# A change to a kernel

A Trainium2 kernel in raw Bass. Each change is traced through the code before it is run; then its result is given, and at the end why.

## The inputs

From the reference program:

~~~python
D_MODEL = 1024
BATCH = 1
SEQ = 512
DEPTH = 2
DEC_BATCH = 8
DEC_SEQ = 4
PAST_LEN = 1024
PAGE_SIZE = 128
N_MIXERS = 2
N_NSA = (DEPTH + 1) // 2
N_ML = DEPTH // 2
NSA_HEADS = 16
NSA_KV_HEADS = 4
NSA_HPG = NSA_HEADS // NSA_KV_HEADS
HEAD_DIM = D_MODEL // NSA_HEADS
CMP_LEN = 32
CMP_STRIDE = 16
CMP_HID = HEAD_DIM
SEL_BLK = 64
SEL_TOPK = 16
WINDOW = 512
Q_BLK = 128
FORCE_BONUS = 1e4
NSA_Q_W = NSA_HEADS * HEAD_DIM
NSA_KV_W = NSA_KV_HEADS * HEAD_DIM
NSA_IN = NSA_Q_W + 6 * NSA_KV_W + 3 * NSA_HEADS
ML_HEADS = 8
ML_DQK = D_MODEL // (2 * ML_HEADS)
ML_DV = D_MODEL // ML_HEADS
ML_CHUNK = 64
ML_QK_W = ML_HEADS * ML_DQK
ML_V_W = ML_HEADS * ML_DV
ML_IN = 2 * ML_QK_W + 2 * ML_V_W + 2 * ML_HEADS
D_FF = 4 * D_MODEL
CONV_W = 3
RMS_EPS = 1e-6
MASK_NEG = -1e30
kernel_name = "nsa_mlstm_hybrid_decode_step"
~~~

The reference program's inputs, by name, type and shape:

~~~text
x_prompt: float32 [1, 512, 1024]
x_sample: float32 [8, 4, 1024]
cache_nsa_kv: float32 [1, 80, 128, 4, 4, 64]
cache_nsa_win: float32 [1, 8, 512, 2, 4, 64]
state_mlstm_C: float32 [1, 8, 8, 128, 64]
state_mlstm_n: float32 [1, 8, 8, 64]
state_mlstm_m: float32 [1, 8, 8]
state_ffn_conv: float32 [2, 8, 2, 8192]
page_table: int32 [8, 8]
norm_g: float32 [2, 4, 1024]
w_nsa_in: float32 [1, 1024, 2608]
w_nsa_out: float32 [1, 1024, 1024]
w_cmp1: float32 [1, 2, 32, 64, 64]
w_cmp2: float32 [1, 2, 64, 64]
cmp_pos: float32 [1, 32, 2, 64]
w_ml_in: float32 [1, 1024, 3088]
b_ml_gate: float32 [1, 2, 8]
ml_head_norm: float32 [1, 1024]
w_ml_out: float32 [1, 1024, 1024]
w_ffn_up: float32 [2, 1024, 8192]
ffn_conv_w: float32 [2, 3, 8192]
ffn_conv_b: float32 [2, 8192]
w_ffn_down: float32 [2, 4096, 1024]
~~~

## The kernel

This version passes the check below. Parts that the changes do not touch are left out, as marked.

~~~python
from contextlib import ExitStack
import concourse.bass as bass
import numpy as np
from concourse import mybir
F32 = mybir.dt.float32
I32 = mybir.dt.int32
ALU = mybir.AluOpType
ACT = mybir.ActivationFunctionType
AX = mybir.AxisListType.X
P = 128
D = 1024
KT = D // P
SEQ = 512
NB, NS = 8, 4
SMP = NB * NS
T = SEQ + SMP
# ... lines 17 to 24 left out
HEADS, GROUPS, HPG, HD = 16, 4, 4, 64
ROWS = NS * HEADS
NCMP, NCMP_P = 63, 31
NSEL = 17
WIN = 512
MLH, DQK, DV = 8, 64, 128
TILES = [(i * P, P) for i in range(SEQ // P)] + [(SEQ, SMP)]
# ... lines 32 to 34 left out
def tables():
# ... lines 36 to 58 left out
    place = np.arange(NCMP)
# ... lines 60 to 144 left out
def trunk(nc, A, O, at, n_const):
    ctx = ExitStack()
    with ctx:
# ... lines 148 to 151 left out
        PS = ctx.enter_context(nc.psum_tensor("PS", [P, 8, 512], F32))
# ... lines 153 to 156 left out
        CONST = sb("CONST", n_const)
# ... lines 158 to 165 left out
        ones = sb("ones", P)
# ... lines 167 to 171 left out
        ARENA = 30900
        arena = sb("arena", ARENA)
        def const(name, dims=None, **kw):
            c, rows, n = at[name]
            ap = CONST[0:rows, c:c + n]
            return ap.rearrange(dims, **kw) if dims else ap
        ident = CONST[:, at["ident"][0]:at["ident"][0] + P]
        def area(start):
            place = [start]
# ... lines 181 to 193 left out
        QT = a(KT * T, "p (n t) -> p n t", n=KT)
# ... lines 195 to 200 left out
        BP = a(8)
# ... lines 202 to 212 left out
        ST = a(4 * 6, "p (s f g) -> p s f g", s=4, f=3)
# ... lines 214 to 246 left out
        YS4 = [[(0, quad(arena[:, u0_ + 16 * HALF:u0_ + 20 * HALF]))],
               [(0, quad(ring[:, SLOT:SLOT + 4 * HALF]))],
               [(0, quad(ring[:, SLOT + 4 * HALF:SLOT + 7 * HALF])),
                (3, quad(arena[:, free0 + 1536:free0 + 1536 + HALF]))],
               [(0, quad(arena[:, free0 + 1536 + HALF:free0 + 1536 + 3 * HALF])),
                (2, quad(CONST[:, P + 1536:P + 1536 + 2 * HALF]))]]
# ... lines 253 to 256 left out
        SI = arena[:, KT * T:KT * T + 1024].rearrange("p (t q) -> p t q", t=8)
        SO = [arena[:, c:c + 1152] for c in (16000, 32 * T)]
        XO = arena[:, 8704:8704 + 5 * D].rearrange("p (i c) -> p i c", i=5)
        YR = arena[:, 4352:4352 + 5 * D].rearrange("p (i c) -> p i c", i=5)
# ... lines 261 to 263 left out
        SELK = [ring[:, (2 + b) * 2048:(3 + b) * 2048].rearrange("p (g c) -> p g c", g=PAGES) for b in range(2)]
# ... lines 265 to 268 left out
        assert s_.place[0] <= 4 * KVW
# ... lines 270 to 279 left out
        SST, SE = s_(12), s_(60)
        GR = PTS[0:48, 0:2, :].rearrange("p s c -> p (s c)")[:, 0:T]
        PCN, AT = arena[:, g_at:g_at + 64], arena[:, g_at + 64:g_at + 64 + P]
        OP = CONST[:, P:P + 256]
        m_ = area(0)
        QM = m_(4 * T, "p (n t) -> p n t", n=4)
        KM = m_(4 * T, "p (n t) -> p n t", n=4)
        VA = m_(5 * MLH * (DV + 1), "p (i h v) -> p i h v", i=5, h=MLH)
        OS = m_(KT * T, "p (k t) -> p k t", k=KT)
        NUM = m_(2 * MLH * (DV + 1), "p (s c h v) -> p s c h v", s=2, c=4, h=2)
        KW = m_(5 * 512, "p (i h d) -> p i h d", i=5, h=MLH)
        r_at = m_.place[0]
        IG, LF, BB, MS_, R1, C1, WI, EM = (m_(T, rows=MLH) for _ in range(8))
        SQH = arena[0:SMP, r_at:r_at + 1024].rearrange("p (h v) -> p h v", h=MLH)
        KB = arena[0:SMP, r_at:r_at + 1024].rearrange("p (s b d) -> p s b d", s=2, b=NB)
# ... lines 295 to 300 stand in the diff
        TK = m_(160, "p (i q h) -> p i q h", i=5, q=4)
        DCB = m_(96, "p (h g) -> p h g", h=MLH)
        CS = m_(8 * (DV + 1), "p (n g v) -> p n g v", n=4, g=2)
        MST = m_(2 * 8 * 8, "p (s q h) -> p s q h", s=2, q=8)
        MSTS = m_(8 * 8, "p (q h) -> p q h", rows=SMP, q=8)
        MP, DC, GB, DCT = m_(12, rows=MLH), m_(12, rows=MLH), m_(2, rows=MLH), m_(8, rows=MLH)
        DD = m_(96, "p (h g) -> p h g", rows=MLH, h=MLH)
        CT0 = m_(MLH * 4 * (DV + 1), "p (h q v) -> p h q v", h=MLH, q=4)
        N0 = m_(512, "p (h d) -> p h d", rows=NB, h=MLH)
        NR = m_(P, rows=SMP)
        C0 = ring[:, 0:4096].rearrange("p (h b d) -> p h b d", h=MLH, b=NB)
        CO = KW[:, 0].rearrange("p (n g) d -> p n g d", g=2)
# ... lines 313 to 318 stand in the diff
        s_par, s_wg, s_w1, s_pt = sem("s_par"), sem("s_wg"), sem("s_w1l"), sem("s_pt")
        s_w = [sem(f"s_ring{i}") for i in range(RING)]
        s_cst, s_xp, s_xe = sem("s_cst"), sem("s_xp"), sem("s_xe")
        s_sq, s_ss, s_rt, s_nrm = sem("s_sq"), sem("s_ss"), sem("s_rt"), sem("s_nrm")
        s_sqz, s_sqx = sem("s_sqz"), sem("s_sqx")
        s_dc, s_gth = sem("s_dc"), sem("s_gth")
# ... lines 325 to 335 left out
        s_mst, s_gte, s_qke, s_ve, s_oe, s_lg, s_row = (
            sem(n) for n in ("s_mst", "s_gte", "s_qke", "s_ve", "s_oe", "s_lg", "s_row"))
        s_sqm, s_tkm, s_tkv, s_ktm, s_kwv, s_rd = (
            sem(n) for n in ("s_sqm", "s_tkm", "s_tkv", "s_ktm", "s_kwv", "s_rd"))
        s_c0, s_c0t, s_c0e, s_c0d, s_qx = (sem(n) for n in ("s_c0", "s_c0t", "s_c0e", "s_c0d", "s_qx"))
        s_ma, s_md1, s_mex, s_md2, s_sn, s_mi1, s_mit, s_md3, s_md4 = (
            sem(n) for n in ("s_ma", "s_md1", "s_mex", "s_md2", "s_sn", "s_mi1", "s_mit", "s_md3", "s_md4"))
# ... lines 343 to 381 left out
        def turn_engines(name):
            kind = name[0]
# ... lines 384 to 406 left out
        def turned(a_, bank):
            for g2 in range(2):
                for l2 in range(2):
                    dst = CT[64 * l2:64 * l2 + 64, a_ % 3].rearrange("p g c j -> p g (c j)")[:, g2:4:2, :]
                    src = PS[64 * g2:64 * g2 + 64, bank, l2:512:2]
                    yield g2, dst, src.rearrange("p (g x) -> p g x", g=2)
        def turned_pair(t, bank):
            for g2 in range(2):
                for l2 in range(2):
                    dst = CT[64 * l2:64 * l2 + 64, t % 3].rearrange("p g c j -> p g (c j)")[:, g2:4:2, :]
                    src = PS[64 * g2:64 * g2 + 64, bank, :].rearrange("p (g j l s) -> p l g j s", g=2, l=2, s=8)
# ... lines 418 to 420 left out
        def head_rows(p, gp, g2, bank):
            rows = slice(64 * g2, 64 * g2 + 64)
            src = PS[rows, bank, gp * P:(gp + 1) * P].rearrange("p (x g h) -> p g h x", g=4, h=HPG)
# ... lines 424 to 484 left out
        def nsa_pe(pe, out_part):
# ... lines 486 to 590 left out
            def turn_keys(n, b, q):
# ... lines 592 to 597 left out
                for j in range(4):
                    src = (SELK[b][:, 4 * (q % 2) + j, (q // 2) * P:(q // 2 + 1) * P] if q < 4
# ... lines 600 to 642 left out
            def peer_sums(p):
                pe.wait_ge(s_pcn, p + 1)
                mm(PS[0:NCMP, 7, P:2 * P], PCN[:, 0:NCMP], const("peers"), start=True, stop=True).then_inc(s_at, 1)
# ... lines 646 to 649 left out
            def turn_window(p):
# ... lines 651 to 659 left out
                tr(PS[0:NCMP, TURN_BANK[k], P:2 * P], SP_[:, 1600:1663], ident).then_inc(s_jp, 1)
            def turn_selected(p):
# ... lines 662 to 670 left out
                tr(PS[0:SMP, TURN_BANK[k], 0:P], SP_[:, 1024:1056], ident).then_inc(s_jp, 1)
# ... lines 672 to 768 left out
        def nsa_act(act):
            copy = nc.scalar.copy
            def gelu(e1):
                act.wait_ge(s_t2, e1 + 1)
                for c in range(2):
                    last = nc.scalar.activation(GL[0:HD, c, :, 0:NCMP], T2[0:HD, c, :, 0:NCMP], ACT.Gelu_apprx_tanh,
                                                bias=BP[0:HD, c:c + 1])
# ... lines 776 to 788 left out
            for p in range(NP + 2):
# ... lines 790 to 805 left out
                if p < NP:
# ... lines 807 to 819 left out
                    for g2 in range(2):
# ... lines 821 to 824 left out
                        nc.scalar.activation(PB[:, u % 6, 0:w], SB[:, u % 4, 0:w], ACT.Exp, scale=-1.0,
                                             bias=ST[:, p % 4, 0, g2:g2 + 1],
# ... lines 827 to 842 left out
            def exps(p, r, br):
                w, c0 = (NCMP, 1056, 544)[br], KC0[br]
                act.wait_ge(s_snm, 3 * p + r + 1)
                nc.scalar.activation(SP_[:, c0:c0 + w], SP_[:, c0:c0 + w], ACT.Exp, scale=-1.0,
                                     bias=SST[:, 4 * br:4 * br + 1],
# ... lines 848 to 857 left out
            def second_batch(n, heads_of):
# ... lines 859 to 872 left out
                for c in range(2):
                    last = nc.scalar.activation(GL[:, c, :, 0:NCMP], T2[:, c, :, 0:NCMP], ACT.Gelu_apprx_tanh,
                                                bias=BP[:, c:c + 1])
# ... lines 876 to 904 left out
        def nsa_dve(dve, chain):
# ... lines 906 to 932 left out
            def biased(p, heads=(0, 1)):
# ... lines 934 to 948 left out
                for g2 in heads:
# ... lines 950 to 954 left out
                    bias = const("negd")[:, (3 - i) * P:512]
# ... lines 956 to 958 left out
            def weighed(p):
# ... lines 960 to 975 left out
                for g2 in range(2):
                    u = 2 * p + g2
                    c = 24 * (n // 4) + 12 * g2 + 3 * (n % 4) + br
                    v.tensor_scalar(PB[:, u % 6, 0:w], PB[:, u % 6, 0:w], st[:, 2, g2:g2 + 1],
                                    G[:, i, c:c + 1], ALU.mult, ALU.mult).then_inc(s_sc, 1)
# ... lines 981 to 1021 left out
            def queries(p):
                if p >= 1:
                    dve.wait_ge(s_sqk, 3 * p)
                for gp in range(2):
                    for g2 in range(2):
# ... lines 1027 to 1029 left out
                        src = QT[rows, 4 * gp:4 * gp + 4, SEQ + 8 * p:SEQ + 8 * p + 8]
# ... lines 1031 to 1079 left out
            def share(p, r, br):
# ... lines 1081 to 1083 left out
                v.tensor_scalar(SP_[:, c0:c0 + w], SP_[:, c0:c0 + w], SST[:, 4 * br + 3:4 * br + 4],
                                GS[:, p, br:br + 1], ALU.mult, ALU.mult).then_inc(s_ssc, 1)
            def sample_front(p):
# ... lines 1087 to 1091 left out
                reduced(SP_[:, 1600:1663], PS[:, 7, 64:64 + NCMP], const("s_cmp"), -FLOOR, 0).then_inc(s_snm, 1)
                fc.link(v.memset(turn[0:1, 1:2], 0.0))
                reduced(SP_[:, 1568:1600], PS[:, 7, 32:64], new, SST[:, 8:9], 2).then_inc(s_snm, 1)
            def sample_shares(p):
# ... lines 1096 to 1098 left out
                v.tensor_scalar(PCN[:, 0:NCMP], SP_[:, 1600:1663], SST[:, 3:4], None, ALU.mult).then_inc(s_pcn, 1)
                dve.wait_ge(s_pcn, p + 1)
                v.tensor_scalar(SP_[:, 1600:1663], PCN[:, 0:NCMP], GS[:, p, 0:1], None, ALU.mult).then_inc(s_ssc, 1)
# ... lines 1102 to 1155 left out
        W129 = DV + 1
        INTER = [(0, 1, 2), (3, 4, 5), (6, 7)]
        OUT_ORDER = [0, 1, 6, 7, 2, 3, 4, 5]
        def out_slot(m):
            return W_MO + (0, 2, 3, 1)[m // 2]
        def turned_heads(k):
# ... lines 1162 to 1167 stand in the diff
            cols = lambda k: w_ml[:, :, k * 256:(k + 1) * 256]
            sp.wait_ge(s_mm, M_DN[0] + 16)
            with nc.allow_non_contiguous_dma(reason="80 gate biases and maxima change places"):
                sp.dma_start(GB, A["b_ml_gate"][0].rearrange("g h -> h g")).then_inc(s_mst, 16)
                sp.dma_start(MP[:, 4:12], A["state_mlstm_m"][0].rearrange("b h -> h b")).then_inc(s_mst, 16)
# ... lines 1173 to 1178 stand in the diff
            for q in range(4):
                sp.dma_start(NR[8 * q:8 * q + 8, :].rearrange("h (b d) -> h b d", b=2),
                             A["state_mlstm_n"][0, 2 * q:2 * q + 2].rearrange("b h d -> h b d")).then_inc(s_c0, 16)
            sp.dma_start(N0.rearrange("b h d -> b (h d)"), A["state_mlstm_n"][0].rearrange("b h d -> b (h d)"))\
# ... lines 1183 to 1190 stand in the diff
            sp.wait_ge(s_cso, 16 * (MLH + 1))
            load(W_MO + 2, outs(1))
            load(W_MO + 3, outs(2))
            sp.wait_ge(s_mm, M_MOG + 16)
            load(W_MO + 1, outs(3))
        def ml_pe(pe, x_sum, z_sum):
            mm, tr = nc.tensor.matmul, nc.tensor.transpose
            col = slice(SEQ, T)
            idn = ident[0:8, 0:8]
# ... lines 1200 to 1219 left out
            def token_columns():
                pe.wait_ge(s_qke, 16)
                pe.wait_ge(s_lg, 7)
                for i, (t0, rows) in enumerate(TILES):
                    for q, row in enumerate((WI, EM, LF, C1)):
                        tr(PS[0:rows, 4, 32 * i + 8 * q:32 * i + 8 * q + 8], row[:, t0:t0 + rows], idn)
                tr(PS[0:NB, 5, 128:136], DC[:, 4:12], idn)
                pe.wait_ge(s_cst2, 1)
                mm(PS[:, 5, 0:96], ones[0:MLH, :], DD.rearrange("p h g -> p (h g)"), start=True, stop=True)\
                    .then_inc(s_tkm, 1)
            def turn_keys(i):
                t0, rows = TILES[i]
                if i >= 2:
                    pe.wait_ge(s_kwv, i - 1)
                for n in range(4):
                    last = tr(PS[0:rows, 6 + i % 2, n * P:(n + 1) * P], KM[:, n, t0:t0 + rows], ident)
                last.then_inc(s_ktm, 1)
            pe.wait_ge(s_gte, 4)
            for m in range(10):
                pr, i = divmod(m, 5)
# ... lines 1240 to 1245 left out
                t0, rows = TILES[i]
                r0 = k0 % RING
                for k in range(KT):
                    if i < 4:
                        last = mm(PS[0:rows, m % 4, :], HT[:, k, t0:t0 + rows], R[:, r0:r0 + 2, k, :],
# ... lines 1251 to 1256 left out
                last.then_inc(s_mm, 1)
                if m == 3:
                    token_columns()
                elif 4 <= m <= 8:
                    turn_keys(m - 4)
# ... lines 1262 to 1285 stand in the diff
                if u % 4 == 0:
                    pe.wait_ge(s_w[k0 % RING], loaded(k0))
                if u >= 2:
                    pe.wait_ge(s_oe, u - 1)
                else:
                    pe.wait_ge(s_tkv, 1)
# ... lines 1292 to 1295 left out
            def intra(u):
                n, c = divmod(u, 4)
                pe.wait_ge(s_md2, scored(u))
                if u:
                    pe.wait_ge(s_md3, u)
                for h2 in range(2):
                    last = mm(PS[:, 3, h2 * W129:(h2 + 1) * W129], SM[:, 0, h2, :], VA[:, c, 2 * n + h2, :],
# ... lines 1303 to 1309 stand in the diff
                    rows = slice(64 * (h % 2), 64 * (h % 2) + 64)
                    c0 = 256 + 32 * (h // 2)
                    last = mm(PS[0:SMP, 6 + h % 2, c0:c0 + 32], KM[rows, h // 2, col], QM[rows, h // 2, col],
                              start=True, stop=True)
                last.then_inc(s_ma, 1)
            def turn_state(j):
                if j == 0:
                    pe.wait_ge(s_c0, 16 * (MLH + 5))
                if j < 2:
                    pe.wait_ge(s_md2, 2)
                else:
                    pe.wait_ge(s_c0e, j - 1)
                if j == 0:
                    last = tr(PS[:, 6, 0:32], NR, ident[0:32, 0:32])
                else:
                    for q in range(4):
                        last = tr(PS[:, 6 + j % 2, q * P:(q + 1) * P],
                                  C0[:, j - 1, 2 * q:2 * q + 2, :].rearrange("p b d -> p (b d)"), ident)
                last.then_inc(s_c0t, 1)
            def state_update(h):
# ... lines 1330 to 1336 left out
                mm(PS[:, 6 + h % 2, :], VA[0:SMP, 4, h, 0:DV], KB[0:SMP, h % 2].rearrange("p b d -> p (b d)"),
                   start=True, stop=True).then_inc(s_cu, 1)
            def sum_update():
                pe.wait_ge(s_cn, 7)
                mm(PS[0:NB, 6, :], const("s_own"), KW[0:SMP, 4].rearrange("p h d -> p (h d)"), start=True, stop=True)\
# ... lines 1342 to 1441 left out
            for m in range(4):
                pe.wait_ge(*((s_md2, scored(15)), (s_md4, 16), (s_mi1, 16), (s_md3, 16))[m])
# ... lines 1444 to 1471 left out
        def ml_act(act, x_squares, root):
            copy = nc.scalar.copy
            def gate_rows(h):
                act.wait_ge(s_mst, 32)
                act.wait_ge(s_mm, M_MG + 1 + 9 * h)
                for g, row in enumerate((IG, LF)):
                    nc.scalar.activation(row[:, half(h)], PS[32 * g:32 * g + MLH, h, 0:HALF], ACT.Identity,
                                         bias=GB[:, g:g + 1]).then_inc(s_gte, 1)
            def query_keys(h, n):
                act.wait_ge(s_mm, M_MG + 2 + 9 * h + n)
                dst = (QM if n < 4 else KM)[:, n % 4, half(h)]
# ... lines 1483 to 1495 left out
            nc.scalar.activation(R1, LF, ACT.Abs).then_inc(s_lg, 1)
            act.wait_ge(s_lg, 1)
            nc.scalar.activation(R1, R1, ACT.Exp, scale=-1.0).then_inc(s_lg, 1)
            act.wait_ge(s_lg, 2)
            nc.scalar.activation(R1, R1, ACT.Ln, bias=ones[0:MLH, 0:1]).then_inc(s_lg, 1)
# ... lines 1501 to 1503 left out
            act.wait_ge(s_row, 1)
            nc.scalar.activation(WI, WI, ACT.Exp).then_inc(s_lg, 1)
            nc.scalar.activation(EM, MS_, ACT.Exp, scale=-1.0).then_inc(s_lg, 1)
            nc.scalar.activation(LF, LF, ACT.Exp).then_inc(s_lg, 1)
            nc.scalar.activation(DC, DC, ACT.Exp).then_inc(s_lg, 1)
            def squares(u):
                n, c = divmod(u, 4)
# ... lines 1511 to 1517 stand in the diff
            def head_root(n):
                act.wait_ge(s_ms, n + 1)
                st = MST[:, n % 2]
                nc.scalar.activation(st[:, 4, :], st[:, 3, :], ACT.Sqrt, bias=eps[:, 0:1], scale=1.0 / DV)\
# ... lines 1522 to 1532 left out
            def sample_rows(g):
                act.wait_ge(s_sn, g + 1)
                bank = (7, 6, 7)[g]
                for j, h in enumerate(INTER[g]):
                    last = nc.scalar.activation((RT, RR)[h // 4][0:SMP, (h % 4) * W129:(h % 4 + 1) * W129],
# ... lines 1538 to 1550 stand in the diff
                    act.wait_ge(s_ma, scored(u))
                    for h2 in range(2):
                        last = nc.scalar.activation(NUM[:, n % 2, c, h2, :], PS[:, 2, h2 * W129:(h2 + 1) * W129], ACT.Copy,
# ... lines 1554 to 1559 stand in the diff
                m, h = divmod(u, 2)
# ... lines 1561 to 1567 stand in the diff
                        state_copy(j)
                elif u == 12:
                    sample_rows(0)
                elif u == 13:
                    sample_rows(1)
# ... lines 1573 to 1580 left out
            nc.scalar.activation(MSTS[:, 4, :], MSTS[:, 3, :], ACT.Sqrt, bias=eps[0:SMP, 0:1], scale=1.0 / DV)\
# ... lines 1582 to 1587 left out
        def ml_dve(dve, chain):
# ... lines 1589 to 1591 left out
            v.memset(VA[:, :, :, DV:W129], 1.0)
# ... lines 1593 to 1598 left out
            chain.link(v.scalar_tensor_tensor(out=LF, in0=LF, scalar=0.0, in1=R1, op0=ALU.min, op1=ALU.subtract))
            chain.link(v.tensor_tensor_scan(BB, EM, LF, 0.0, ALU.mult, ALU.add))
            chain.link(v.tensor_tensor_scan(MS_[:, 0:SEQ], LF[:, 0:SEQ], IG[:, 0:SEQ], 0.0, ALU.add, ALU.max))
            dve.wait_ge(s_mst, 32)
# ... lines 1603 to 1608 left out
            tt(R1, BB, MS_, ALU.subtract)
# ... lines 1610 to 1616 left out
            tt(DC, DC, MP, ALU.add).then_inc(s_row, 1)
            def spread_decays():
                dve.wait_ge(s_lg, 7)
                tt(DD, DC.unsqueeze(1).to_broadcast([MLH, MLH, 12]),
                   ident[0:8, 0:8].unsqueeze(2).to_broadcast([MLH, MLH, 12]), ALU.mult).then_inc(s_cst2, 1)
            def token_columns():
# ... lines 1623 to 1626 left out
                v.tensor_copy(DCT, PS[0:NB, 5, 128:136]).then_inc(s_tkv, 1)
# ... lines 1628 to 1635 left out
                dve.wait_ge(s_tkv, 1)
                dve.wait_ge(s_soo, 160)
            def weighted_keys(i):
                rows = TILES[i][1]
                dve.wait_ge(s_ktm, i + 1)
                tt(KW[0:rows, i], PS[0:rows, 6 + i % 2, :].rearrange("p (h d) -> p h d", h=MLH),
                   TK[0:rows, i, 2, :].unsqueeze(2).to_broadcast([rows, MLH, DQK]), ALU.mult).then_inc(s_kwv, 1)
# ... lines 1643 to 1662 left out
            def sum_add():
                dve.wait_ge(s_c0, 16 * (MLH + 5))
                chain.link(tt(N0, N0, DCT.unsqueeze(2).to_broadcast([NB, MLH, DQK]), ALU.mult))
                dve.wait_ge(s_cu, MLH + 1)
                tt(N0, N0, PS[0:NB, 6, :].rearrange("p (h d) -> p h d", h=MLH), ALU.add).then_inc(s_cn, 1)
            def ratios(st, done):
                chain.link(v.reciprocal(st[:, 2, :], st[:, 0, :]))
                done()
                chain.link(tt(st[:, 3, :], st[:, 1, :], st[:, 2, :], ALU.mult))
                tt(st[:, 3, :], st[:, 3, :], st[:, 2, :], ALU.mult).then_inc(s_ms, 1)
            def scales(st):
                chain.link(v.reciprocal(st[:, 5, :], st[:, 4, :]))
                chain.link(tt(st[:, 6, :], st[:, 5, :], st[:, 2, :], ALU.mult))
            def denominators(n):
                st = MST[:, n % 2]
                d = NUM[:, n % 2].rearrange("p c h v -> p (c h) v")[:, :, DV]
                chain.link(v.scalar_tensor_tensor(out=st[:, 0, :], in0=d, scalar=-1.0, in1=d, op0=ALU.mult, op1=ALU.max))
                by_chunk = st[:, 0, :].rearrange("p (c h) -> p c h", c=4)
                chain.link(tt(by_chunk, by_chunk, TK[:, 0:4, 1, 2 * n:2 * n + 2], ALU.max))
                ratios(st, lambda: dve.wait_ge(s_sqm, 8 * (n + 1)))
            def normed_heads(n):
# ... lines 1684 to 1687 left out
                tt(num, num, st[:, 6, :].unsqueeze(2).to_broadcast([P, 8, DV]), ALU.mult).then_inc(s_hv, 1)
            def gated(n):
                dve.wait_ge(s_mt, n + 1)
                dve.wait_ge(s_mrt, 2 * n + 2)
                for h2 in range(2):
                    v.scalar_tensor_tensor(out=turned_heads(2 * n + h2)[:, 0:SEQ], in0=PS[:, 6 + h2, :],
                                           scalar=HN[:, 2 * n + h2:2 * n + h2 + 1], in1=OS[:, 2 * n + h2, 0:SEQ],
                                           op0=ALU.mult, op1=ALU.mult).then_inc(s_mo, 1)
            def sample_biased():
                dve.wait_ge(s_ma, 2)
# ... lines 1698 to 1704 stand in the diff
                last.then_inc(s_md2, 1)
            def sample_add(g):
                dve.wait_ge(s_sn, 4 + g)
                dve.wait_ge(s_sne, g + 1)
                bank = (6, 7, 4)[g]
                for j, h in enumerate(INTER[g]):
                    num = (RT, RR)[h // 4][0:SMP, (h % 4) * W129:(h % 4 + 1) * W129]
                    last = tt(num, num, PS[0:SMP, bank, j * W129:(j + 1) * W129], ALU.add)
                last.then_inc(s_sna, 1)
            sample_heads = [row[0:SMP, 0:4 * W129].rearrange("p (h v) -> p h v", h=4) for row in (RT, RR)]
            def sample_denominators():
                dve.wait_ge(s_sna, 3)
                dve.wait_ge(s_cu, MLH)
                for r, num in enumerate(sample_heads):
                    d = num[:, :, DV]
                    last = v.scalar_tensor_tensor(out=MSTS[:, 0, 4 * r:4 * r + 4], in0=d, scalar=-1.0, in1=d,
                                                  op0=ALU.mult, op1=ALU.max)
                    for h in range(4):
                        v.tensor_tensor_reduce(out=SQH[:, 4 * r + h, :], in0=num[:, h, 0:DV], in1=num[:, h, 0:DV],
                                               scale=1.0, scalar=0.0, op0=ALU.mult, op1=ALU.add,
# ... lines 1725 to 1727 left out
                chain.link(tt(MSTS[:, 0, :], MSTS[:, 0, :], TK[0:SMP, 4, 1, :], ALU.max))
                ratios(MSTS, lambda: None)
            def sample_normed():
                dve.wait_ge(s_mrt, 9)
                scales(MSTS)
                for r, num in enumerate(sample_heads):
                    last = tt(num[:, :, 0:DV], num[:, :, 0:DV],
                              MSTS[:, 6, 4 * r:4 * r + 4].unsqueeze(2).to_broadcast([SMP, 4, DV]), ALU.mult)
                last.then_inc(s_hv, 1)
            def sample_gated():
                dve.wait_ge(s_mt, 5)
                for h in range(MLH):
# ... lines 1740 to 1755 stand in the diff
                                                      op0=ALU.mult, op1=ALU.add)
# ... lines 1757 to 1767 stand in the diff
                elif n and c == 3:
                    gated(n - 1)
                dve.wait_ge(s_mit, u + 1)
                dve.wait_ge(s_mi1, u + 1)
                if c == 0 and n >= 2:
                    dve.wait_ge(s_mt, n - 1)
                num = NUM[:, n % 2, c, :, :]
                ps = PS[:, 3, 0:2 * W129].rearrange("p (h v) -> p h v", h=2)
                if c:
                    tt(num, num, ps, ALU.add).then_inc(s_md3, 1)
                else:
                    v.tensor_copy(num, ps).then_inc(s_md3, 1)
# ... lines 1780 to 1791 left out
            dve.wait_ge(s_md3, 16)
            denominators(3)
            sample_add(2)
            sample_denominators()
            normed_heads(3)
            gated(3)
            sample_normed()
            sample_gated()
# ... lines 1800 to 1816 stand in the diff
                    pool.wait_ge(s_cu, h - 1)
                else:
                    pool.wait_ge(s_kwv, 5)
                g.tensor_tensor(KB[0:SMP, h % 2], KW[0:SMP, 4, h, :].unsqueeze(1).to_broadcast([SMP, NB, DQK]), own,
                                ALU.mult).then_inc(s_kb, 1)
            def decayed(h):
                pool.wait_ge(s_c0t, h + 2)
                g.tensor_tensor(C0[:, h], C0[:, h], DCB[:, h, 4:12].unsqueeze(2).to_broadcast([P, NB, DQK]), ALU.mult)\
                    .then_inc(s_c0d, 1)
            def store(h):
# ... lines 1827 to 1839 stand in the diff
                elif s in (3, 4, 5, 6):
                    if s == 3:
                        pool.wait_ge(s_tkv, 1)
                        pool.wait_ge(s_c0, 16 * (MLH + 5))
# ... lines 1844 to 1874 left out
        def up_blocks(l, g):
            ka, kg = up_slots(l, g)
            c = slice((g % 2) * P, (g % 2) * P + P)
# ... lines 1878 to 1896 left out
        def _(sp):
            def slot(k, src):
# ... lines 1899 to 1901 left out
                sp.dma_start(R[:, r], src).then_inc(s_w[r], 16)
            sp.dma_start(CONST[:, 0:P], A["const"][:, 0:P]).then_inc(s_x, 16)
# ... lines 1904 to 1916 left out
            sp.dma_start(CONST[:, P:n_const], A["const"][:, P:n_const]).then_inc(s_wg, 16)
# ... lines 1918 to 1981 left out
        def _(pe):
# ... lines 1983 to 1985 left out
            def setup():
# ... lines 1987 to 2006 left out
                tr(PS[:, 7, 0:64], RNG[0:64, :], ident[0:64, 0:64]).then_inc(s_xp, 1)
# ... lines 2008 to 2034 left out
                tr(PS[:, 7, 384:512], RCB[:, :], ident).then_inc(s_xp, 1)
# ... lines 2036 to 2190 left out
            def residual_out():
                for n, (i, hf) in enumerate(PIECES):
                    t0, rows = TILES[i]
# ... lines 2194 to 2343 left out
            def turn_piece(n, bank):
                i, hf = PIECES[n]
                t0, rows = TILES[i]
# ... lines 2347 to 2349 left out
            def turn_roots(bank, tiles, done):
                pe.wait_ge(s_rt, summed(7, done))
                for i in tiles:
                    t0, rows = TILES[i]
# ... lines 2354 to 2385 left out
        def _(act):
            copy = nc.scalar.copy
            def setup():
# ... lines 2389 to 2397 left out
                def kept(i, hf):
                    t0, rows = TILES[i]
# ... lines 2400 to 2403 left out
                    else:
                        act.wait_ge(s_xe, XE["h4"])
                        copy(XT[:, :, t0:t0 + rows], PS[:, 2, 0:256].rearrange("p (k t) -> p k t", k=8)).then_inc(s_sq, 1)
# ... lines 2407 to 2474 left out
            def project():
                for n in range(8):
# ... lines 2477 to 2480 left out
                    nc.scalar.activation(halves(QT[:, n, :]), PS[:, 2 * (n % 4):2 * (n % 4) + 2, 0:HALF], ACT.Copy,
                                         scale=const("qscale")[:, n:n + 1]).then_inc(s_qe, 1)
# ... lines 2483 to 2493 left out
            def ffn(l):
                cw = CW[:, :].rearrange("p (l j c) -> p l j c", l=2, j=3)
                cb = CB[:, :].rearrange("p (l c) -> p l c", l=2)
                def newest(g):
                    u = FU * l + g
                    for ag in range(2):
# ... lines 2500 to 2504 left out
                        nc.scalar.activation(CV[:, 2 * (g % 2) + ag, :], U[:, 2 * (g % 2) + ag, 2:562], ACT.Identity,
                                             bias=cb[:, l, n:n + 1], scale=cw[:, l, 2, n:n + 1]).then_inc(s_c1, 1)
# ... lines 2507 to 2579 left out
        def _(dve):
            v = nc.vector
            chain = Chain(dve, s_dc)
            def setup():
# ... lines 2584 to 2593 left out
                def scaled_tile(i):
                    t0, rows = TILES[i]
                    for hf in range(2):
                        dve.wait_ge(s_xp, NORMAL[i] + hf + 1)
                        ps = PS[:, 4 * (i % 2) + 2 + hf, :].rearrange("p (k t) -> p k t", k=4)
# ... lines 2599 to 2616 left out
                v.tensor_tensor(HT[:, :, SEQ:T], PS[:, 2, 256:512].rearrange("p (k t) -> p k t", k=8),
                                NG[:, 0:8].unsqueeze(2).to_broadcast([P, 8, SMP]), ALU.mult).then_inc(s_xe, 1)
# ... lines 2619 to 2644 left out
            def joined_runs(idx, cols, plain=()):
# ... lines 2646 to 2652 left out
                for n, (a_, b_) in enumerate(runs):
                    if a_ in plain:
                        v.scalar_tensor_tensor(out=ZT[:, a_, cols], in0=ZT[:, a_, cols], scalar=gain(idx, a_),
                                               in1=RR[:, cols], op0=ALU.mult, op1=ALU.mult).then_inc(s_dc, 1)
# ... lines 2657 to 2664 left out
            def scaled(idx, h, ks=range(KT)):
                for k in ks:
                    v.scalar_tensor_tensor(out=HT[:, k, half(h)], in0=XT[:, k, half(h)], scalar=gain(idx, k),
                                           in1=RR[:, half(h)], op0=ALU.mult, op1=ALU.mult).then_inc(s_nrm, 1)
# ... lines 2669 to 2772 left out
            def ffn(l):
# ... lines 2774 to 2817 left out
                def gated(g):
# ... lines 2819 to 2825 left out
                    tt(y[:, SEQ:T].rearrange("p (b s) -> p b s", b=NB),
                       ca[:, 512:560].rearrange("p (b s) -> p b s", b=NB)[:, :, 2:6],
                       cg[:, 512:560].rearrange("p (b s) -> p b s", b=NB)[:, :, 2:6], ALU.mult).then_inc(s_y, 1)
# ... lines 2829 to 2848 left out
                def pair_out(cp):
                    c = 4 * l + cp
                    p1, q7, q5 = P1T[0], Q7T[0], P1T[1]
                    ps = lambda j: PS[:, (7 * cp + j) % 8, 0:HALF]
                    z1, z2 = ZT[:, 2 * cp, :], ZT[:, 2 * cp + 1, :]
                    dve.wait_ge(s_da, 3 * c + 3)
                    tt(z1[:, 0:HALF], p1, ps(1), add).then_inc(s_de, 1)
                    dve.wait_ge(s_dp, 6 * c + 6)
                    tt(p1, p1, ps(5), add).then_inc(s_de, 1)
# ... lines 2858 to 2863 left out
                    tt(z1[:, HALF:T], p1, ps(2), add).then_inc(s_de, 1)
                    dve.wait_ge(s_mm, M_DN[l] + 4 * cp + 4)
                    tt(z2[:, 0:HALF], q7, ps(6), add).then_inc(s_de, 1)
                    dve.wait_ge(s_de, 7 * c + 7)
                    dve.sem_inc(s_z, 2)
                def last_pair(h):
                    c, p1, q7 = 3, P1T[1], Q7T[1]
                    ps = lambda j: PS[:, (7 * 3 + j) % 8, 0:HALF]
                    z1, z2 = ZT[:, 6, :], ZT[:, 7, :]
                    if h == 0:
                        dve.wait_ge(s_da, 3 * c + 1)
                        dve.wait_ge(s_dp, 6 * c + 2)
                        tt(z1[:, 0:HALF], p1, ps(1), add).then_inc(s_de, 1)
                        dve.wait_ge(s_dp, 6 * c + 4)
                        tt(p1, p1, ps(5), add).then_inc(s_de, 1)
# ... lines 2879 to 2883 left out
                        tt(z2[:, 0:HALF], q7, ps(6), add).then_inc(s_de, 1)
                        dve.wait_ge(s_dp, 6 * c + 6)
                        tt(p1, p1, ps(2), add).then_inc(s_de, 1)
                    else:
                        dve.wait_ge(s_mm, M_DN[0] + FD)
                        tt(z2[:, HALF:T], q7, ps(4), add).then_inc(s_de, 1)
                        dve.wait_ge(s_de, 7 * c + 5)
                        tt(z1[:, HALF:T], p1, ps(4), add).then_inc(s_de, 1)
# ... lines 2892 to 2906 left out
            def finish():
# ... lines 2908 to 2910 left out
                for n, (i, hf) in enumerate(PIECES):
# ... lines 2912 to 2920 left out
                    v.scalar_tensor_tensor(out=y, in0=PS[0:rows, bank, :], scalar=RS[1][0:rows, i:i + 1], in1=y,
                                           op0=ALU.mult, op1=ALU.add).then_inc(s_nrm, 1)
# ... lines 2923 to 3035 left out
~~~

## The check

Each version is built for the chip and then run in the instruction-level simulator with its race detector on. The run must end, and the outputs must be finite and agree with the reference within bounds. A version can fail by a data race, a semaphore race, a deadlock, NaN or inf, wrong values, a read of memory that it has not written, or a refusal by the build. The simulator fills memory that was never written with NaN and refuses most reads of bytes that still belong to an earlier tile.

## Change 1, to the kernel above

~~~diff
--- before.py
+++ after.py
@@ -295,6 +295,7 @@
         EXS = arena[0:SMP, r_at + 2 * T:r_at + 2 * T + 256].rearrange("p (h t) -> p h t", h=MLH)
         SMS = arena[0:SMP, r_at + 2 * T + 256:r_at + 2 * T + 512].rearrange("p (h t) -> p h t", h=MLH)
         QX = arena[:, r_at + 6 * T:r_at + 6 * T + 1024].rearrange("p (h q t) -> p h q t", h=MLH, q=4)
+        rd_at = m_.place[0]
         RD = m_(512, "p (s c) -> p s c", rows=MLH, s=2)
         EX = m_(512, "p (s h t) -> p s h t", s=2, h=2)
         SM = m_(512, "p (s h t) -> p s h t", s=2, h=2)
@@ -313,6 +314,9 @@
         SQ5 = OS
         def squared(idx):
             return SQ5 if idx in (5, 6) else SQ
+        RB = [CONST[:, P + 1024 * b:P + 1024 * (b + 1)].rearrange("p (h t) -> p h t", h=2) for b in range(2)]
+        SQJ = [arena[:, rd_at:rd_at + 256].rearrange("p (h v) -> p h v", h=2), SM[:, 1]]
+        rsc = nc.dram_tensor("decay_scratch", (MLH, T), F32, kind="Internal").ap()
         gsc = nc.dram_tensor("gate_scratch", (SMP, 48), F32, kind="Internal").ap()
         xsc = nc.dram_tensor("residual_scratch", (T, D), F32, kind="Internal").ap()
         s_x, s_x1, s_x2, s_x3 = sem("s_x"), sem("s_x1"), sem("s_x2"), sem("s_x3")
@@ -1162,6 +1166,8 @@
             return (QM if k % 2 == 0 else KM)[:, k // 2, :]
         def scored(u):
             return u + 2 if u else 1
+        def opened(u):
+            return u + 1 if u < 2 else u + 2
         def ml_loads(sp):
             def load(k, src):
                 sp.dma_start(R[:, k % RING], src).then_inc(s_w[k % RING], 16)
@@ -1173,6 +1179,14 @@
             for k in range(10):
                 sp.wait_ge(s_mm, freed(W_ML + k - RING))
                 load(W_ML + k, cols(k))
+            def decay_rows(n):
+                src = rsc[2 * n:2 * n + 2, 0:SEQ].unsqueeze(0).to_broadcast([P, 2, SEQ])
+                sp.dma_start(RB[n % 2], src).then_inc(s_mst, 16)
+            sp.wait_ge(s_row, 1)
+            sp.dma_start(rsc[:, :], R1).then_inc(s_mst, 16)
+            sp.wait_ge(s_mst, 48)
+            decay_rows(0)
+            decay_rows(1)
             sp.wait_ge(s_mm, M_MV + 10)
             for h in range(MLH):
                 sp.dma_start(C0[:, h], A["state_mlstm_C"][0, :, h].rearrange("b v d -> v b d")).then_inc(s_c0, 16)
@@ -1183,8 +1197,12 @@
                 .then_inc(s_c0, 16)
             sp.wait_ge(s_mm, M_MOG + 4)
             load(W_ML + 12, cols(10))
+            sp.wait_ge(s_rd, 5)
+            decay_rows(2)
             sp.wait_ge(s_mm, M_MOG + 8)
             load(W_ML + 13, cols(11))
+            sp.wait_ge(s_rd, 10)
+            decay_rows(3)
             outs = lambda m: w_mo[:, :, m * 256:(m + 1) * 256]
             sp.wait_ge(s_mm, M_MOG + 12)
             load(W_MO, outs(0))
@@ -1262,24 +1280,20 @@
             def front(u):
                 n, c = divmod(u, 4)
                 toks = slice(c * P, (c + 1) * P)
-                pe.wait_ge(s_rd, scored(u))
                 if u == 0:
                     pe.wait_ge(s_ve, 10)
                     pe.wait_ge(s_kwv, 5)
                 else:
                     pe.wait_ge(s_md2, scored(u - 1))
                     pe.wait_ge(s_md4, u)
-                mm(PS[:, 0, 0:256], ones[0:MLH, :], RD[:, (scored(u) - 1) % 2, :], start=True, stop=True)
                 for h2 in range(2):
                     rows = slice(64 * h2, 64 * h2 + 64)
-                    mm(PS[:, h2, 256:384], KM[rows, n, toks], QM[rows, n, toks], start=True, stop=True)
+                    mm(PS[:, h2, 384:512], KM[rows, n, toks], QM[rows, n, toks], start=True, stop=True)
                 if c:
                     pe.wait_ge(s_mi1, u)
                     mm(PS[:, 2, 0:2 * W129], QM[:, n, toks], CS[:, n, :, :], start=True, stop=True)
-                for h2 in range(2):
-                    last = mm(PS[64 * h2:64 * h2 + 64, 1, 0:W129], KW[:, c, 2 * n + h2, :], VA[:, c, 2 * n + h2, :],
-                              start=True, stop=True)
-                last.then_inc(s_ma, 1)
+                mm(PS[:, 1, 0:2 * W129], KW[:, c, 2 * n:2 * n + 2, :].rearrange("p h d -> p (h d)"),
+                   VA[:, c, 2 * n:2 * n + 2, :], start=True, stop=True).then_inc(s_ma, 1)
             def gate_half(u):
                 m, h = divmod(u, 2)
                 k0 = W_ML + (8, 9, 12, 13)[m // 2]
@@ -1303,7 +1317,7 @@
                               start=True, stop=True)
                 last.then_inc(s_mit, 1)
             def sample_scores():
-                pe.wait_ge(s_rd, 2)
+                pe.wait_ge(s_rd, 1)
                 mm(PS[0:SMP, 6, 0:256], ones[0:MLH, 0:SMP], RD[:, 1, :], start=True, stop=False)
                 mm(PS[0:SMP, 6, 0:256], C1[:, col], idn.unsqueeze(2).to_broadcast([8, 8, SMP]), start=False, stop=True)
                 for h in range(MLH):
@@ -1511,7 +1525,7 @@
                 act.wait_ge(s_md3, u + 1)
                 if u >= 2:
                     act.wait_ge(s_sqm, 2 * (u - 1))
-                junk = (EX, SM)[u % 2][:, 1]
+                junk = SQJ[u % 2]
                 for h2 in range(2):
                     nc.scalar.activation(junk[:, h2, :], NUM[:, n % 2, c, h2, 0:DV], ACT.Square,
                                          accum_out=MST[:, n % 2, 1, 2 * c + h2:2 * c + h2 + 1]).then_inc(s_sqm, 1)
@@ -1538,13 +1552,20 @@
                                                 PS[0:SMP, bank, j * W129:(j + 1) * W129], ACT.Copy,
                                                 scale=TK[0:SMP, 4, 0, h:h + 1])
                 last.then_inc(s_sne, 1)
+            def decays(u):
+                n, c = divmod(u, 4)
+                act.wait_ge(s_rd, u + 2)
+                if u == 0:
+                    act.wait_ge(s_tkv, 1)
+                for h2 in range(2):
+                    last = nc.scalar.activation(EX[:, u % 2, h2, :], EX[:, u % 2, h2, :], ACT.Exp,
+                                                bias=TK[:, c, 3, 2 * n + h2:2 * n + h2 + 1])
+                last.then_inc(s_mex, 1)
+            decays(0)
             for u in range(16):
                 n, c = divmod(u, 4)
-                act.wait_ge(s_md1, scored(u))
-                for h2 in range(2):
-                    last = nc.scalar.activation(EX[:, 0, h2, :], EX[:, 0, h2, :], ACT.Exp,
-                                                bias=TK[:, c, 3, 2 * n + h2:2 * n + h2 + 1])
-                last.then_inc(s_mex, 1)
+                if u < 15:
+                    decays(u + 1)
                 if c:
                     if n >= 2:
                         act.wait_ge(s_mt, n - 1)
@@ -1554,6 +1575,8 @@
                                                     scale=TK[:, c, 0, 2 * n + h2:2 * n + h2 + 1])
                     last.then_inc(s_mi1, 1)
                 else:
+                    if u:
+                        act.wait_ge(s_md3, u)
                     act.sem_inc(s_mi1, 1)
                 if u:
                     squares(u - 1)
@@ -1561,7 +1584,7 @@
                 act.wait_ge(s_mm, M_MOG + u + 1)
                 copy(OS[:, m, half(h)], PS[:, 4 + u % 2, 0:HALF]).then_inc(s_oe, 1)
                 if u == 0:
-                    act.wait_ge(s_md1, 2)
+                    act.wait_ge(s_md1, 1)
                     nc.scalar.activation(EXS, EXS, ACT.Exp).then_inc(s_mex, 1)
                 elif u in (2, 3, 4, 5):
                     for j in ((0, 1), (2, 3), (4, 5, 6), (7, 8))[u - 2]:
@@ -1698,7 +1721,7 @@
                 tt(EXS, PS[0:SMP, 6, 0:256].rearrange("p (h t) -> p h t", h=MLH),
                    const("s_causal").unsqueeze(1).to_broadcast([SMP, MLH, SMP]), ALU.add).then_inc(s_md1, 1)
             def sample_weights():
-                dve.wait_ge(s_mex, 2)
+                dve.wait_ge(s_mex, 3)
                 for h2 in range(2):
                     last = tt(SMS[:, h2:8:2, :], EXS[:, h2:8:2, :],
                               PS[0:SMP, 6 + h2, 256:384].rearrange("p (h t) -> p h t", h=4), ALU.mult)
@@ -1740,16 +1763,18 @@
                     v.scalar_tensor_tensor(out=turned_heads(h)[:, SEQ:T], in0=PS[:, 5, 32 * h:32 * h + 32],
                                            scalar=HN[:, h:h + 1], in1=OS[:, h, SEQ:T],
                                            op0=ALU.mult, op1=ALU.mult).then_inc(s_mo, 1)
-            causal = const("causal").unsqueeze(1).to_broadcast([P, 2, P])
             for u in range(16):
                 n, c = divmod(u, 4)
                 dve.wait_ge(s_ma, scored(u))
-                tt(EX[:, 0], PS[:, 0, 0:256].rearrange("p (h t) -> p h t", h=2), causal, ALU.add).then_inc(s_md1, 1)
+                dve.wait_ge(s_mex, opened(u))
+                if u:
+                    dve.wait_ge(s_mit, u)
+                tt(SM[:, 0], EX[:, u % 2], PS[:, 0:2, 384:512], ALU.mult).then_inc(s_md2, 1)
                 if c:
                     dve.wait_ge(s_md4, u)
                 for h2 in range(2):
                     rows = slice(64 * h2, 64 * h2 + 64)
-                    ps = PS[rows, 1, 0:W129]
+                    ps = PS[rows, 1, h2 * W129:(h2 + 1) * W129]
                     if c:
                         last = v.scalar_tensor_tensor(out=CS[rows, n, h2, :], in0=CS[rows, n, h2, :],
                                                       scalar=DCB[rows, 2 * n + h2, c:c + 1], in1=ps,
@@ -1757,11 +1782,8 @@
                     else:
                         last = v.tensor_copy(CS[rows, n, h2, :], ps)
                 last.then_inc(s_md4, 1)
-                dve.wait_ge(s_mex, scored(u))
-                if u:
-                    dve.wait_ge(s_mit, u)
-                tt(SM[:, 0], EX[:, 0], PS[:, 0:2, 256:384], ALU.mult).then_inc(s_md2, 1)
                 if n and c == 0:
+                    dve.wait_ge(s_md3, u)
                     denominators(n - 1)
                 elif n and c == 1:
                     normed_heads(n - 1)
@@ -1800,17 +1822,18 @@
             dve.wait_ge(s_mlo, 80)
         def ml_pool(pool):
             g = nc.gpsimd
-            def rows_spread(w):
-                if w >= 2:
-                    pool.wait_ge(s_ma, w - 1)
-                if w == 1:
-                    n, t0, hs, k = SMP, SEQ, slice(0, 8), 8
-                else:
-                    hp, c = divmod(max(w - 1, 0), 4)
-                    n, t0, hs, k = P, c * P, slice(2 * hp, 2 * hp + 2), 2
-                g.tensor_tensor(RD[:, w % 2, :].rearrange("p (h t) -> p h t", h=k),
-                                R1[:, t0:t0 + n].unsqueeze(1).to_broadcast([MLH, k, n]),
-                                ident[0:8, hs].unsqueeze(2).to_broadcast([MLH, k, n]), ALU.mult).then_inc(s_rd, 1)
+            def rows_spread():
+                g.tensor_tensor(RD[:, 1, :].rearrange("p (h t) -> p h t", h=MLH),
+                                R1[:, SEQ:T].unsqueeze(1).to_broadcast([MLH, MLH, SMP]),
+                                ident[0:8, 0:8].unsqueeze(2).to_broadcast([MLH, MLH, SMP]), ALU.mult).then_inc(s_rd, 1)
+            causal = const("causal").unsqueeze(1).to_broadcast([P, 2, P])
+            def masked_rows(u):
+                n, c = divmod(u, 4)
+                if c == 0:
+                    pool.wait_ge(s_mst, 48 + 16 * max(n + 1, 2))
+                if u >= 2:
+                    pool.wait_ge(s_md2, scored(u - 2))
+                g.tensor_tensor(EX[:, u % 2], RB[n % 2][:, :, c * P:(c + 1) * P], causal, ALU.add).then_inc(s_rd, 1)
             own = const("s_own").unsqueeze(2).to_broadcast([SMP, NB, DQK])
             def spread(h):
                 if h >= 2:
@@ -1827,13 +1850,14 @@
                 pool.wait_ge(s_cn, h + 1)
                 pool.dma_start(O["mlstm_C_sample"][0, :, h].rearrange("b v d -> v b d"), C0[:, h]).then_inc(s_cso, 16)
             pool.wait_ge(s_row, 1)
-            rows_spread(0)
-            rows_spread(1)
+            rows_spread()
             with nc.allow_non_contiguous_dma(reason="72 maxima change places"):
                 pool.dma_start(O["mlstm_m_sample"][0].rearrange("b h -> h b"), MS_[:, SEQ + NS - 1:T:NS]).then_inc(s_mlo, 16)
                 pool.dma_start(O["mlstm_m_prompt"][0].rearrange("b h -> h b"), MS_[:, SEQ - 1:SEQ]).then_inc(s_mlo, 16)
-            for s in range(15):
-                rows_spread(s + 2)
+            masked_rows(0)
+            masked_rows(1)
+            for s in range(14):
+                masked_rows(s + 2)
                 if s == 1:
                     spread(0)
                     spread(1)
~~~

### Trace

1. The hunks, in order.
- Layout: `rd_at` names the start of RD.
- Names: `RB` is two [P,2,512] views of CONST columns P..P+2048. `SQJ` is RD's first 256 columns on all partitions, and SM[:,1]. `rsc` is a DRAM scratch [8,544].
- `opened(u)`: s_mex thresholds.
- SP: R1 is stored to rsc, then four broadcast loads `decay_rows(n)`, all on s_mst; new waits on s_row, s_mst and s_rd.
- PE `front`: the s_rd wait and the ones@RD matmul go. Scores move to columns 384:512 of banks 0 and 1, and the two state matmuls become one, to bank 1 columns 0:258.
- `sample_scores`: s_rd 1 instead of 2.
- ACT: `squares` takes new junk. `decays(u)` runs one unit ahead on EX[:,u%2]. A s_md3 wait is added, and the sample waits on s_md1 1.
- DVE: `sample_weights` waits s_mex 3. The score product moves ahead of the state update, the mask add goes, and the h2 columns of bank 1 change. A s_md3 wait precedes `denominators`.
- Pool: `rows_spread` is kept for samples only; `masked_rows(u)` writes EX; the loop is 14 long.

2. s_mst totals. GB and MP give 32, the rsc store 48, `decay_rows(0)` and `(1)` 64 and 80, `(2)` 96, `(3)` 112. Pool waits `48 + 16 * max(n + 1, 2)`: 80, 80, 96, 112. Can a partial sum of two DMAs meet a wait, as the Trainium skill's DMA page warns for DMAs sharing a semaphore? 48 and the first 80 are full sums of all issued by then, and the second 80 repeats a wait that Pool has already passed. `decay_rows(2)` is issued at s_rd 5 and `(3)` at s_rd 10. s_rd 10 is masked_rows(8), which itself waited for 96, so (2) has landed before (3) starts. The older waits for 32 (ACT gates, DVE) lie before s_row 1, and the store starts only after s_row 1. No ambiguity.

3. rsc and R1. Pool already reads R1 after s_row 1, and the store waits for the same value. The rereads wait for 48, so the DRAM write has landed. R1 is at r_at+4T..5T. SQH and KB use r_at..r_at+1024, EXS and SMS 2T..2T+512, QX from 6T, so none lies on R1. The source `rsc[2n:2n+2, 0:SEQ]` broadcast to [P,2,512] matches RB's shape, with 512-element contiguous runs.

4. RB reuse. s_rd is 1 after `rows_spread`, then u+2 after masked_rows(u). `decay_rows(2)` overwrites RB[0] after s_rd 5 = masked_rows(3), the last n=0 reader. `decay_rows(3)` overwrites RB[1] after 10, past masked_rows(7) at 9. Ordered.

5. Does RB cover a table still needed (causal, s_own, s_causal)? Printed overlays already put OP at P..P+256 and a YS4 slot at P+1536..P+2080, so those parts were already dead tables. Columns P+256..P+1536 depend on the table order, which is left out, so nothing printed shows a clash. Former readers of the YS4 slot are FFN 0's matmuls, before the gate matmuls that s_row needs.

6. EX, first trips. masked_rows(0), (1) need no s_md2. masked_rows(2) waits `scored(0)`=1, masked_rows(3) waits 3. s_md2 runs u=0:1, sample:2, u=1:3, so each wait is the product that read the same EX half. ACT decays(u) waits s_rd u+2, exactly masked_rows(u). DVE's s_mex: decays(0)=1, decays(1)=2, EXS=3, decays(2)=4, up to decays(15)=17. `opened` gives 1, 2, 4, ..., 17. `sample_weights` at 3 matches EXS. The bias TK is covered by the s_tkv wait in decays(0).

7. Values. EX = R1[head 2n+h2, t] + causal, then exp with bias TK column 3 of the same head and chunk. This is what ones@RD plus causal formed. Masked entries still exponentiate to zero.

8. State matmul. lhsT is KW heads 2n, 2n+1 as 128 columns, rhs 2x129 = 258 columns, within 512. Rows 64*h2.. with columns h2*129.. are head h2's own block, and DVE reads just that. The cross blocks are never read. Scores at 384:512 miss 0:258. Each matmul is its own start/stop group, so clearing the bank's bits harms no open sum (the Trainium skill's PSUM page: bits are cleared, not data).

9. PSUM banks 0 and 1 against DVE. front(u+1) waits `s_md2` scored(u) and `s_md4` u+1, so both DVE readings of u are over. DVE starts u after s_ma scored(u). The closing matmuls wait s_md2 scored(15) for bank 0, and s_md4 16 for bank 1. Bank 1's score read precedes that. No bank conflict. The product has one PSUM input and one SBUF input, legal for VectorE; the Pool add touches SBUF only.

10. SM[:,0] is rewritten after `s_mit` u, intra(u-1)'s completion, the same guard as before. With the product ahead of s_md4, does PE close a loop? front(u+1) already waited for both; intra(u) needs s_md2 scored(u) and s_md3 u, from trip u-1. DVE trip u+1 needs intra(u). No cycle by these waits.

11. ACT one trip ahead. At trip u, decays(u+1) needs masked_rows(u+1), hence s_md2 of u-1, hence front(u-1), decays(u-1), intra(u-2): all earlier. u=0 needs only masked_rows(1). The new `act.wait_ge(s_md3, u)` at c=0 asks for DVE trip u-1, whose s_mi1 u came from ACT trip u-1. No cycle.

12. SP loads. s_row 1 falls before M_MV+10, since token_columns at m=3 waits s_lg 7. Load W_ML+12 is issued before the s_rd 5 wait. s_rd 5 needs only unit 1's product. W_ML+13 follows M_MOG+8, used from gate half 12. s_rd 10 needs unit 6's product and decay_rows(2), already issued. `decay_rows(3)` is needed by ACT at trip 11, and its M_MOG+8 comes with gate half 7. No wait turns back.

13. Pool's sample work at s=3..6 stands before masked_rows(s+3), where it formerly stood before the rows of unit s+2, so Pool has one more unit of lead. State copies on ACT run in trips 2..5. The exact heads per step are left out, and so is any step at s=14.

14. Junk and NUM. SQJ[0] is RD's slot 0, no longer written by Pool; RD[:,1] is disjoint. SQJ[1] is not SM[:,0]. `squares` keeps its s_sqm wait at distance two. `denominators` now has s_md3 u, covering the last NUM write. ACT's NUM write still waits s_ma and, from n=2, s_mt.

15. Weighing: no fault follows from the printed lines. The riskiest access is the broadcast load over RB in CONST, closed for reuse by `sp.wait_ge(s_rd, 5)` and `(s_rd, 10)`. Its overlap with live tables rests on left-out offsets. The forecast is a pass.

Verdict before the run: it passes the check (chance of passing: 80 in 100).

### Result

The version passed the check. It also gave the right result on a Trainium2 chip.

## Why change 1 passed

A near version failed with a data race:

~~~text
RaceCondition: Single-core race (core 0)
READ(arena) without proper synchronization with prior op WRITE(arena) which is DVE instruction #1986, but this READ is only synchronized with DVE instructions through #1985.
Prior Instruction I-17155 : DVE TensorTensor wait:S[s_mi1]>=4 out=[dt.float32@arena_set+14638:[[30900, 128], [1, 258]]] in=[dt.float32@arena_set+14638:[[30900, 128], [1, 258]], dt.float32@PS_set+1536:[[4096, 128], [1, 258]]] op=AluOpType.add  update:S[s_md3]++1
[cut]
~~~

From that version to this one:

~~~diff
--- before.py
+++ after.py
@@ -1202,5 +1202,5 @@
             sp.wait_ge(s_mm, M_MOG + 8)
             load(W_ML + 13, cols(11))
-            sp.wait_ge(s_rd, 9)
+            sp.wait_ge(s_rd, 10)
             decay_rows(3)
             outs = lambda m: w_mo[:, :, m * 256:(m + 1) * 256]
@@ -1784,4 +1784,5 @@
                 last.then_inc(s_md4, 1)
                 if n and c == 0:
+                    dve.wait_ge(s_md3, u)
                     denominators(n - 1)
                 elif n and c == 1:
~~~

The weak point is VectorE reading its own result. At c == 0, `denominators(n - 1)` reads column DV of `NUM[:, (n - 1) % 2]`, whose last chunk was written at the end of trip u-1 by the add that increments s_md3.

In the starting kernel, trip u's mask add raised s_md1, ACT's exp waited for it, and VectorE waited for `s_mex` before `denominators`. That round trip ran through a VectorE instruction later than the NUM write, so it likely ordered the write. The change removes that add. s_mex for unit u now follows Pool's `masked_rows(u)`, which, of VectorE's trips, waits only for the product of u-2. `dve.wait_ge(s_mit, u)` reaches `intra(u-1)`, which asks only for s_md3 u-1 and the product of u-1, and `s_ma` reaches `front(u)`, which asks for s_md4 u, the state update of trip u-1. All of these come before that NUM write. `dve.wait_ge(s_md3, u)` restores the order.

The near version lacks that line. It also waits for s_rd 9 instead of 10 before `decay_rows(3)`; that wait concerns RB, which lies in CONST, and the count of s_mst (step 2), so it is not the arena race reported. Its message names the add with `wait:S[s_mi1]>=4`, so u = 3, writing arena and raising s_md3; the race is an arena read covered one instruction short. The reader's own line is cut, but the write's offset 14638 is chunk 3 of `NUM[:, 0]`, and the added wait stands right before `denominators(0)` at u = 4, which reads that chunk. The rule is in the VectorE page: a same-engine read-after-write needs a semaphore. That page also says one intervening VectorE op removed the stale read. Here a product and two copies intervene, so chip harm is doubtful (not run).

The trace in hindsight. Step 14 holds the deciding line: "`denominators` now has s_md3 u, covering the last NUM write". It does not say that the removed s_md1 to s_mex round trip had given that order, so the need for the line went unexplained, and step 15 ranked the RB reuse as riskiest instead.

Step 5 rested on left-out table offsets and on a guess about the former readers. Step 13 left the sample heads and any step at s=14 open. The pass settles both for the simulator, and the right chip result agrees for its run.

To carry over. When an engine's round trip through another engine is removed or moved ahead, list that engine's later reads of its own earlier writes and check that a remaining wait covers the last write.
